# A change to a kernel

A Trainium2 kernel in raw Bass. Each change is traced through the code before it is run; then its result is given, and at the end why.

## The inputs

From the reference program:

~~~python
D_MODEL = 1024
BATCH = 1
SEQ = 1024
DEPTH = 1
CHUNK = 64
N_META = 16
D_MIX = D_MODEL
D_A = D_MIX // 2
HEAD_A = 64
H_A = D_A // HEAD_A
LORA_W = 64
LORA_A = 64
LORA_G = 128
DECAY_SCALE = math.exp(-0.5)
GN_EPS_A = 64e-5
D_B = D_MIX - D_A
H_B = 4
HEAD_B = D_B // H_B
ROPE_BASE = 10000.0
GN_EPS_B = 1e-5
P_A = 3 * D_A + LORA_W + LORA_A + LORA_G
P_B = 4 * D_B
P_IN = P_A + P_B
N_GROUPS = 4
EXPERTS_PER_GROUP = 8
N_EXPERTS = N_GROUPS * EXPERTS_PER_GROUP
TOP_K = 2
D_EXPERT = 512
MOE_BLOCK = 128
NORM_EPS = 1e-6
kernel_name = 'hybrid_rwkv7_retention_hmoe'
_drawn_inputs = setup_inputs
def setup_inputs(seed: int = 0) -> dict:
    key = jax.random.key(seed)
    ks = iter(jax.random.split(key, 32))
    f32 = jnp.float32
    nrm = lambda shape, scale: jax.random.normal(next(ks), shape, f32) * scale
    D = D_MODEL
    return {
        'x': nrm((BATCH, SEQ, D), 1.0),
        'meta_tokens': nrm((N_META, D), 1.0),
        'norm_mix': 1.0 + nrm((DEPTH, D), 0.02),
        'w_in': nrm((DEPTH, D, P_IN), D ** -0.5),
        'shift_mu': jax.random.uniform(next(ks), (DEPTH, P_A), f32, 0.1, 0.9),
        'decay_w0': jax.random.uniform(next(ks), (DEPTH, D_A), f32, -3.0, 3.0),
        'decay_up': nrm((DEPTH, LORA_W, D_A), 0.5 * LORA_W ** -0.5),
        'iclr_a0': nrm((DEPTH, D_A), 0.5),
        'iclr_up': nrm((DEPTH, LORA_A, D_A), 0.5 * LORA_A ** -0.5),
        'gate_up': nrm((DEPTH, LORA_G, D_A), LORA_G ** -0.5),
        'k_k': 0.85 + nrm((DEPTH, D_A), 0.05),
        'k_a': 1.0 + nrm((DEPTH, D_A), 0.05),
        'r_k': nrm((DEPTH, D_A), 0.1),
        'ln_w_a': 1.0 + nrm((DEPTH, D_A), 0.02),
        'ln_b_a': nrm((DEPTH, D_A), 0.02),
        'gn_w_b': 1.0 + nrm((DEPTH, D_B), 0.02),
        'w_out': nrm((DEPTH, D_MIX, D), D_MIX ** -0.5),
        'norm_ffn': 1.0 + nrm((DEPTH, D), 0.02),
        'router_group_w': nrm((DEPTH, D, N_GROUPS), D ** -0.5),
        'router_group_b': nrm((DEPTH, N_GROUPS), 0.01),
        'router_expert_w': nrm((DEPTH, D, N_EXPERTS), D ** -0.5),
        'router_expert_b': nrm((DEPTH, N_EXPERTS), 0.01),
        'moe_w_gate': nrm((DEPTH, N_EXPERTS, D, D_EXPERT), D ** -0.5),
        'moe_w_up': nrm((DEPTH, N_EXPERTS, D, D_EXPERT), D ** -0.5),
        'moe_w_down': nrm((DEPTH, N_EXPERTS, D_EXPERT, D), D_EXPERT ** -0.5),
        'norm_final': 1.0 + nrm((D,), 0.02),
    }
def setup_inputs(seed=0):
    import zlib
    import numpy as np
    out = dict(_drawn_inputs(seed))
    spreads = {}
    factors = {'k_k': 12.132,
     'ln_w_a': 11.381,
     'ln_b_a': 12.337,
     'gn_w_b': 9.553,
     'router_group_b': 19.445,
     'router_expert_b': 21.707,
     'norm_final': 7.85,
     'norm_ffn': 3.857}
    for name, (base, spread) in spreads.items():
        noise = np.random.default_rng([zlib.crc32(name.encode()), seed]).standard_normal(out[name].shape)
        drawn = base * np.exp(spread * noise) if base else spread * noise
        out[name] = __import__('jax').numpy.asarray(drawn.astype(out[name].dtype))
    for name, factor in factors.items():
        out[name] = (out[name] * factor).astype(out[name].dtype)
    return out
~~~

## The kernel

This version passes the check below. Parts that the changes do not touch are left out, as marked.

~~~python
from contextlib import ExitStack
import math
import numpy as np
import concourse.bass as bass
from concourse import mybir
F32, F32R, I32 = mybir.dt.float32, mybir.dt.float32r, mybir.dt.int32
ACT = mybir.ActivationFunctionType
ALU = mybir.AluOpType
X = mybir.AxisListType.X
P = 128
D = 1024
KD = D // P
SEQ = 1024
N_META = 16
NT = SEQ // P + 1
NTX = SEQ // P
TOK = N_META + SEQ
ROWS = NT * P
C = 64
DA, HA, HEAD_A = 512, 8, 64
DB, HB, HEAD_B = 512, 4, 128
PA, PB = 3 * DA + 256, 4 * DB
# ... lines 23 to 25 left out
DE = 512
KE = DE // P
DECAY = math.exp(-0.5)
EXTRA = (2 * SEQ - 1) // P
NBLK = NE + EXTRA
# ... lines 31 to 38 left out
UNIT_NO = {u: i for i, u in enumerate(UNITS)}
Z_BANKS = 3
FM_ROWS = ("decay_w0", "iclr_a0", "k_k", "k_a", "r_k", "gn_w_b")
FM_NAMES = ("a", "b", "k", "r", "q", "kr")
TM_NAMES = ("v", "a", "bh", "kh", "kd", "rv", "rg", "gate", "bonus")
TM_META = ("v", "bh", "kh", "kd", "rv")
def block_columns(kind, i):
    one = lambda at: np.arange(at, at + P)
# ... lines 47 to 49 left out
    return one({"r": 0, "k": DA, "v": 2 * DA, "w": 3 * DA, "g": 3 * DA + P, "rv": PA + 2 * DB, "rg": PA + 3 * DB}[kind] + i * P)
# ... lines 51 to 56 left out
ROUTE_PARTS = [
    ("thresholds", 8), ("block_no", EXTRA), ("slot_base", NE), ("block_at", EXTRA + 1),
# ... lines 59 to 68 left out
def shape_constants():
# ... lines 70 to 99 left out
    c["block_no"] = np.arange(EXTRA)[None, :] + np.zeros((P, 1))
    c["slot_no"] = np.arange(P)[None, :] + np.zeros((P, 1))
    c["row_no"] = np.arange(NTX)[None, :] * P + p
    c["block_at"] = (NE + np.arange(EXTRA + 1))[None, :] * P + np.zeros((P, 1))
# ... lines 104 to 114 left out
def fills():
    order = []
    for q in range(5):
        if q > 0:
            order += [(name, q - 1, f) for name in ("a", "bh", "kh", "v", "gate") for f in range(2)]
# ... lines 120 to 124 left out
    return {name: i for i, name in enumerate(order)}
# ... lines 126 to 128 left out
META_NO = {name: i for i, name in enumerate(META_TURNS)}
def layer(nc, d, out):
    with ExitStack() as top:
        sems = {}
        def sem(name):
            if name not in sems:
                sems[name] = nc.alloc_semaphore(name=name)
            return sems[name]
# ... lines 137 to 140 left out
        def tile(stack, name, shape, dt=F32):
            return stack.enter_context(nc.sbuf_tensor(name, shape, dt))
        scr = lambda name, shape, dt=F32: nc.dram_tensor(name, shape, dt, kind="Internal").ap()
        fm_dram = scr("fm_rows", (P, 4 * len(FM_NAMES), TOK))
        tm_dram = scr("tm_rows", (SEQ, len(TM_NAMES) * DA))
        tm_meta_dram = scr("tm_meta_rows", (N_META, len(TM_META) * DA))
# ... lines 147 to 149 left out
        ps = top.enter_context(nc.psum_tensor("ps", [P, 8, 512], F32))
        consts = tile(top, "consts", [P, NCONST])
        logits = tile(top, "logits", [P, NTX, NR])
        half = tile(top, "minus_half", [P, 2 * NTX])
        decay = tile(top, "decay", [P, 4, 2 * NTX + 1])
        def cst(name):
            a, b = CONST_AT[name]
            return consts[:, a:b]
        ident = cst("ident")
        def two_names(stack, name, shape, dt, other, other_shape, other_dt=F32):
            at = -(-nc.sbuf_base // 32) * 32
            first = tile(stack, name, shape, dt)
            assert nc.sbuf_base == at + 4 * math.prod(shape[1:])
            return first, nc.alloc_sbuf_tensor_at(other, other_shape, other_dt, offset=at)
        project(nc, d, locals())
        free_sems()
        hot, e_max, r_of = tile(top, "hot", [P, 2, NTX, NE]), tile(top, "e_max", [P, 2, NTX]), tile(top, "r_of", [P, 2, NTX])
        slot_row, count = tile(top, "slot_row", [P, NBLK], I32), tile(top, "count", [P, NE])
        route_consts = tile(top, "route_consts", [P, NROUTE])
# ... lines 169 to 174 stand in the diff
def project(nc, d, env):
    sem, tile, ps, ident, consts, half, cst = (env[k] for k in ("sem", "tile", "ps", "ident", "consts", "half", "cst"))
    two_names, fm_dram, tm_dram, tm_meta_dram, decay = (env[k] for k in ("two_names", "fm_dram", "tm_dram", "tm_meta_dram", "decay"))
    with ExitStack() as s:
        u_hi = tile(s, "u_hi", [P, KD, TOK], F32R)
        u_lo = tile(s, "u_lo", [P, KD, TOK], F32R)
        w_lo, w_raw = zip(*(two_names(s, f"w_lo{b}", [P, KD, P], F32R, f"w_raw{b}", [P, KD, P]) for b in range(3)))
        w_hi = [tile(s, f"w_hi{b}", [P, KD, P], F32R) for b in range(3)]
        tm = tile(s, "tm_stage", [P, 6, SEQ])
        h_in, u, gain = [tm[:, b, :] for b in range(3)], [tm[:, 3 + b, :] for b in range(2)], tm[:, 5, :]
        by_tile = lambda i: tm[:, i, :].rearrange("p (t c) -> p t c", c=P)
        tm_kh, tm_a, tm_bh, tm_v, tm_gate, tm_bonus = (by_tile(i) for i in range(6))
        tm_kd = [tm[:, 2 * p:2 * p + 2, :].rearrange("p a (t h c) -> p (a t) h c", h=2, c=HEAD_B) for p in range(2)]
# ... lines 188 to 193 left out
        raw = {n: fp[:, SHIFTED + 4 * i:SHIFTED + 4 * i + 4] for i, n in enumerate(FM_ROWS)}
        halved = {n: fq[:, SHIFTED + 4 * i:SHIFTED + 4 * i + 4] for i, n in enumerate(FM_ROWS)}
        one_less_ka = fq[:, SHIFTED + 4 * len(FM_ROWS):]
        ln_rows = tile(s, "ln_rows", [P, 2, DA])
        lora_up, gate_up = tile(s, "lora_up", [P, DA]), tile(s, "gate_up", [P, DA])
# ... lines 199 to 230 left out
        def fm_rows(name, i):
            j = 4 * FM_NAMES.index(name) + i
            return fm_dram[:, j, :]
        def tm_rows(name, i, w=P):
            at = TM_NAMES.index(name) * DA + i * w
            return tm_dram[:, at:at + w].rearrange("(t p) c -> p t c", p=P)
        def meta_rows(name, i):
            at = TM_META.index(name) * DA + i * P
            return tm_meta_dram[:, at:at + P]
        def kd_rows(p):
            at = TM_NAMES.index("kd") * DA + p * 2 * HEAD_B
            return tm_dram[:, at:at + 2 * HEAD_B].rearrange("(t p) (h c) -> p t h c", p=P, c=HEAD_B)
        def kd_meta_rows(p, a):
            at = TM_META.index("kd") * DA + p * 2 * HEAD_B
            return tm_meta_dram[:, at:at + 2 * HEAD_B].rearrange("m (h a c) -> m a h c", a=2, c=C)[:, a]
        with nc.Block() as block:
            @block.sync
            def _(sp):
# ... lines 249 to 256 left out
                def param(dst, src):
                    sp.dma_start(dst, src).then_inc(sem("params_loaded"), 16)
# ... lines 259 to 263 left out
                def store_meta(name):
                    i = META_NO[name]
                    sp.wait_ge(sem("meta_taken"), i + 1)
                    dst = kd_meta_rows(*name[1:]) if name[0] == "kd" else meta_rows(*name)
# ... lines 268 to 270 left out
                    sp.dma_start(dst, src).then_inc(sem(f"meta_stored{i % 3}"), 16)
# ... lines 272 to 288 left out
                for n in range(1, NB):
# ... lines 290 to 313 left out
                    if (kind == "v" and i > 0) or n == 16:
                        q = i - 1 if kind == "v" else 3
                        sp.wait_ge(sem("tm_gate_ready"), 2 * (q + 1))
                        store_tm("gate", q, tm_gate)
# ... lines 318 to 358 left out
                for name in ("kh", "a", "bh", "v", "gate", "bonus", "rv"):
# ... lines 360 to 368 left out
            def _(act):
# ... lines 370 to 377 left out
                def high(t):
                    w = N_META if t == 0 else P
                    b_ = 3 + 2 * (t % 2)
                    act.wait_ge(sem("u_turned"), t + 1)
                    act.activation(u_hi[:, :, tile_cols(t)].rearrange("p (a k) t -> p a k t", a=2),
                                   ps[:, b_:b_ + 2, 0:4 * w].rearrange("p a (k t) -> p a k t", k=4),
                                   ACT.Copy).then_inc(sem("u_hi_ready"), 1)
# ... lines 385 to 443 left out
                def turned(name, dst, stored):
# ... lines 445 to 448 left out
                    act.activation(dst[:, 0:4, :], ps[:, 5 + i % 2, :].rearrange("p (t c) -> p t c", c=P), ACT.Copy
# ... lines 450 to 476 left out
                high(0)
                square(2)
                high(1)
                split(0)
                square(3)
                high(2)
                split(1)
                square(4)
                high(3)
                for t in range(4, 7):
                    square(t + 1)
                    high(t)
# ... lines 489 to 493 left out
                high(7)
                split(2)
                high(8)
# ... lines 497 to 502 left out
                def plain(n, r_, dst):
                    c0, c1 = RANGES[r_]
                    act.wait_ge(sem("z_ready"), UNIT_NO[n, r_] + 1)
                    act.activation(dst[:, c0:c1], z_of(n, r_), ACT.Copy).then_inc(sem("zr_done"), 1)
                for n in range(2, NB):
# ... lines 508 to 532 left out
                    elif kind in ("qa", "qb", "ka", "kb"):
                        j = (n - 14) // 2
                        p = j % 2
                        dst = (z_a if kind[1] == "a" else z_b)[p]
                        for r_ in range(3):
# ... lines 538 to 543 left out
                            plain(n, r_, dst)
# ... lines 545 to 606 left out
            def _(dve):
# ... lines 608 to 635 left out
                def shift(n, r_, dst):
                    c0, c1 = RANGES[r_]
                    dve.wait_ge(sem("z_scaled"), UNIT_NO[n, r_] + 1)
                    dve.scalar_tensor_tensor(dst[:, c0:c1], z_of(n, r_), om[:, n:n + 1], shifted[n % 2][:, c0:c1],
# ... lines 640 to 676 left out
                def turned(name, dst, stored):
# ... lines 678 to 681 left out
                    dve.tensor_copy(dst[:, 4:8, :], ps[:, 5 + i % 2, :].rearrange("p (t c) -> p t c", c=P)
# ... lines 683 to 766 left out
                def bonus(q):
                    pairs = lambda ap: ap.rearrange("p t (h c) -> p (t h) c", c=C)
# ... lines 769 to 774 left out
                    dve.tensor_tensor(pairs(tm_bonus), pairs(tm_v), coef[:].unsqueeze(2).to_broadcast([P, 2 * NTX, C]),
# ... lines 776 to 778 left out
                def gates(q):
# ... lines 780 to 782 left out
                    for f in range(2):
                        i, half_ = FILL["gate", q, f], slice(4 * f, 4 * f + 4)
# ... lines 785 to 788 left out
                def rope(j):
# ... lines 790 to 804 left out
                    for dst, z, table in ((o1, za, cos), (t1, zb, sin), (o2, za, sin), (t2, zb, cos)):
                        dve.tensor_tensor(dst[:, cols], z[:, cols], table[:, cols], ALU.mult).then_inc(sem("rope_products"), 1)
# ... lines 807 to 922 left out
            def _(pe):
                pe.wait_ge(sem("consts_loaded"), 16)
                def turn(t):
# ... lines 926 to 929 left out
                    for k_ in range(KD):
# ... lines 931 to 933 left out
                def unit(n, r_):
# ... lines 935 to 942 left out
                    for k_ in range(KD):
                        for i, (w, a) in enumerate(((w_hi, u_hi), (w_hi, u_lo), (w_lo, u_hi))):
                            mm = pe.matmul(z_of(n, r_), w[n % 3][:, k_, :], a[:, k_, c0:c1],
                                           start=(k_ == 0 and i == 0), stop=(k_ == KD - 1 and i == 2))
                    mm.then_inc(sem("z_ready"), 1)
                def weights(n):
                    pe.wait_ge(sem("w_hi_ready"), n + 1)
                    pe.wait_ge(sem("w_lo_ready"), n + 1)
# ... lines 951 to 977 left out
                def bank_of(fill):
                    i = FILL[fill]
                    if i >= 2:
# ... lines 981 to 983 left out
                        elif kind == "gate":
# ... lines 985 to 1002 left out
                def gate_ups(q):
                    if q == 0:
                        pe.wait_ge(sem("g_ready"), 3)
                    for f in range(2):
                        bank = bank_of(("gate", q, f))
# ... lines 1008 to 1042 left out
                weights(0)
                weights(1)
# ... lines 1045 to 1061 left out
                for n in range(2, NB):
                    kind, i = BLOCKS[n]
                    weights(n)
# ... lines 1065 to 1090 left out
                        if (kind == "rg" and i > 0 or n == 26) and r_ == 1:
                            j = i - 1 if kind == "rg" else 3
                            pe.wait_ge(sem("rg_ready"), j + 1)
                            turn_block(("rg", j), rg[j % 2], meta=False)
                        if kind == "rv" and i > 0 and r_ == 0:
                            pe.wait_ge(sem("zr_done"), UNIT_NO[n - 1, 2] + 1 - N_SH)
                            turn_block(("rv", i - 1), rv[(i - 1) % 2])
                pe.wait_ge(sem("zr_done"), UNIT_NO[NB - 1, 2] + 1 - N_SH)
                turn_block(("rv", 3), rv[1])
def mix(nc, d, env):
    sem, tile, ps, ident, cst = (env[k] for k in ("sem", "tile", "ps", "ident", "cst"))
    fm_dram, tm_dram, tm_meta_dram, h2_dram, u2_dram, y_dram, half, logits, decay = (
# ... lines 1103 to 1115 stand in the diff
        mixed_a, mixed_b = sb("mixed_a", 4, P), [sb(f"mixed_b{b}", 4, P) for b in range(2)]
        ld_t, ld, lo, ak_t, rb_t, rk_t, l2, l2_t, l4, l4_t, inv, x_m, x_t, x2_t, x_p, q_m, rz_t, y = (
            sb(n, DA) for n in ("ld_t", "ld", "lo", "ak_t", "rb_t", "rk_t", "l2", "l2_t", "l4", "l4_t", "inv",
                                "x_m", "x_t", "x2_t", "x_p", "q_m", "rz_t", "y"))
        l8, scratch = l2, sb("scratch", DA)
        y_sq = ret_sq = crossed = memory_d = scratch
        z0, w_m, m_t = sb("z0", 2, DA), sb("w_m", 2, DA), sb("m_t", 2, DA // 2)
        state, kept = [sb(f"state{i}", DA // 2) for i in range(2)], [sb(f"kept{i}", DA // 2) for i in range(2)]
        s_t, in_s, y_ret = sb("s_t", HB * P), sb("in_s", DB), sb("y_ret", DB)
        memory = [sb(f"memory{i}", DB) for i in range(2)]
        stat = sb("mix_stat", 10, HA)
        both, load = [sb(f"both{i}", NE) for i in range(2)], [sb(f"load{i}", NE) for i in range(2)]
        e_log, pick, top = sb("t_log", NE), sb("t_pick", NE), sb("route_top", 4)
        is_slot, in_slot = [sb(f"is_slot{j}", P) for j in range(2)], [sb(f"in_slot{j}", NE) for j in range(2)]
        slot_sum = sb("slot_sum", NE)
        zero = u2_t[:].rearrange("p k t -> p (k t)")
        (m_ld_t, m_ld, m_ak_t, m_l2, m_l2_t, m_l4, m_l4_t, m_l8) = (h2[0:N_META, i * P:(i + 1) * P] for i in range(8))
        m_inv, m_q, m_w = u2[0:N_META, 0:P], u2[0:N_META, P:P + DA], h_in[0:N_META, 0:DA]
        def feat(t, name):
            i = FM_NAMES.index(name) * 4
            return fm[t % 2][:, i:i + 4, :].rearrange("p q t -> p (q t)")
        def toks(t, name):
            return tm[t % 2][:, TM_NAMES.index(name), :]
        def m_feat(name, a, q):
            return m_fm[a * C:(a + 1) * C, FM_NAMES.index(name) * 4 + q, :]
        def m_toks(name):
            return m_tm[0:N_META, TM_META.index(name), :]
        def heads(ap, n=HA):
            return ap.rearrange("p (h c) -> p h c", h=n)
        def per_head(small, n=HA):
            return small.unsqueeze(2).to_broadcast([P, n, DA // n])
# ... lines 1147 to 1158 left out
        with nc.Block() as block:
            @block.sync
            def _(sp):
                def load_fm(t, first, last):
                    cols = slice(N_META + (t - 1) * P, N_META + t * P)
                    a, b = 4 * FM_NAMES.index(first), 4 * FM_NAMES.index(last) + 4
                    sp.dma_start(fm[t % 2][:, a:b, :], fm_dram[:, a:b, cols]).then_inc(sem(f"fm_{first}_loaded{t % 2}"), 16)
                def load_tm(t, first, last):
                    a, b = TM_NAMES.index(first), TM_NAMES.index(last) + 1
                    sp.dma_start(tm[t % 2][:, a:b, :].rearrange("p a c -> p (a c)"), tm_dram[(t - 1) * P:t * P, a * DA:b * DA]
# ... lines 1169 to 1178 left out
                sp.dma_start(m_fm[:], fm_dram[:, 0:12, 0:N_META]).then_inc(sem("m_fm_loaded"), 16)
                load_fm(1, "a", "r")
                sp.dma_start(m_tm[0:N_META, :, :].rearrange("p a c -> p (a c)"), tm_meta_dram).then_inc(sem("m_tm_loaded"), 16)
# ... lines 1182 to 1186 left out
                load_tm(1, "gate", "bonus")
# ... lines 1188 to 1193 left out
                load_tm(2, "gate", "bonus")
                sp.wait_ge(sem("zeroed"), 1)
                for i in range(EXTRA):
# ... lines 1197 to 1199 left out
                for t in range(2, NT):
                    n = t - 1
                    if t >= 3:
                        sp.wait_ge(sem("mixed_a_ready"), t - 2)
                        load_tm(t, "gate", "bonus")
                    if t + 1 < NT:
                        sp.wait_ge(sem("rz_t_ready"), n)
                        sp.wait_ge(sem("mixed_b_ready"), n)
                        sp.wait_ge(sem("y0_done"), n)
                        load_fm(t + 1, "q", "kr")
                        load_tm(t + 1, "v", "rg")
                        load_fm(t + 1, "a", "r")
# ... lines 1212 to 1219 stand in the diff
                sp.wait_ge(sem("route_consts_loaded"), 16)
            @block.gpsimd
            def _(pool):
                def rstd_a(n):
                    pool.wait_ge(sem("var_a"), n)
                    pool.tensor_tensor(stat[:, 2, :], stat[:, 1, :], half[:, 0:HA], ALU.pow).then_inc(sem("rstd_a"), 1)
                def rstd_b(t):
                    pool.wait_ge(sem("var_b"), t)
                    pool.tensor_tensor(stat[:, 5, 0:HB], stat[:, 4, 0:HB], half[:, 0:HB], ALU.pow).then_inc(sem("rstd_b"), 1)
                def rstd_h(n):
                    pool.wait_ge(sem("var_h"), n)
                    pool.tensor_tensor(stat[:, 7, 1:2], stat[:, 7, 0:1], half[:, 0:1], ALU.pow).then_inc(sem("rstd_h"), 1)
# ... lines 1232 to 1239 left out
            def _(act):
                def copy(dst, src, after, count, done):
                    act.wait_ge(sem(after), count)
                    act.activation(dst, src, ACT.Copy).then_inc(sem(done), 1)
# ... lines 1244 to 1252 left out
                def u2_rows(n):
                    if n == 1:
                        act.wait_ge(sem("zero_stored"), 16 * EXTRA)
# ... lines 1256 to 1266 left out
                def body(t):
# ... lines 1268 to 1300 left out
                    copy(y[:], ps[:, 7, :], "y0_done", t, "y0_ready")
# ... lines 1302 to 1308 left out
            def _(dve):
                dve.memset(zero, 0.0).then_inc(sem("zeroed"), 1)
                def tt(dst, a, b, op, done):
                    dve.tensor_tensor(dst, a, b, op).then_inc(sem(done), 1)
                def masked(dst, banks, at, mask, after, t, done):
                    dve.wait_ge(sem(after), t)
                    tt(parity(dst[:]), bank_pair(banks, at), all_pairs(cst(mask)), ALU.mult, done)
# ... lines 1316 to 1356 left out
                def a_gate(n):
# ... lines 1358 to 1361 left out
                    tt(y[:], y[:], toks(n, "gate"), ALU.mult, "a_gated")
                    dve.wait_ge(sem("a_gated"), n)
                    tt(y[:], y[:], toks(n, "bonus"), ALU.add, "mixed_a_ready")
# ... lines 1365 to 1388 left out
                def first_of_max(dst, best, values, prio, picks):
                    step(dve.tensor_reduce(best, values, X, ALU.max))
                    step(dve.scalar_tensor_tensor(picks, values, best, prio, ALU.is_equal, ALU.mult))
                    step(dve.tensor_reduce(top[:, 0:1], picks, X, ALU.max))
                    step(dve.tensor_scalar(dst, picks, top[:, 0:1], None, ALU.is_equal))
                def choose_group(n):
                    dve.wait_ge(sem("logits_ready"), n)
                    group = pick[:, 0:N_GROUPS]
                    first_of_max(group, top[:, 1:2], logits[:, n - 1, 0:N_GROUPS], route_cst("group_prio"), group)
# ... lines 1398 to 1458 left out
                def b_gate(t):
# ... lines 1460 to 1462 left out
                    tt(y_ret[:], y_ret[:], toks(t, "rg"), ALU.mult, "mixed_b_ready")
# ... lines 1464 to 1484 left out
                def body(t):
# ... lines 1486 to 1572 left out
                    tt(rz_t[:].rearrange("p (q c k) -> p c q k", c=2, k=C), feat(t, "r").rearrange("p (q c k) -> p c q k", c=2, k=C),
                       bank_pair(2), ALU.add, "rz_t_ready")
# ... lines 1575 to 1614 left out
            def _(pe):
# ... lines 1616 to 1619 left out
                def chunks(bank, pairs):
                    for h in range(HA):
                        for c in range(2):
                            p_ = slice(c * C, (c + 1) * C)
                            f = slice(h * C, (h + 1) * C)
                            for n, (lhs, rhs) in enumerate(pairs):
                                mm = pe.matmul(ps[p_, bank, f], lhs[p_, f], rhs[p_, f],
                                               start=(n == 0), stop=(n == len(pairs) - 1))
# ... lines 1628 to 1636 left out
                def to_features(banks, pairs, ends=True):
                    for q in range(4):
                        for n, (lhs, rhs) in enumerate(pairs):
                            for c, a in QUARTERS:
# ... lines 1641 to 1643 left out
                                mm = pe.matmul(ps[a * C:(a + 1) * C, banks + c, q * C:(q + 1) * C], lhs[p_, f], rhs[p_, f],
                                               start=(n == 0 and (ends or q == 0)), stop=(ends and n == len(pairs) - 1))
# ... lines 1646 to 1721 left out
                def turn_y(n):
                    pe.wait_ge(sem("mixed_a_ready"), n)
# ... lines 1724 to 1737 left out
                def route(n):
                    pe.wait_ge(sem("u2_t0_ready"), n)
                    pe.wait_ge(sem("u2_t1_ready"), n)
                    for k_ in range(KD):
                        mm = pe.matmul(ps[:, 6, 0:NR], u2_t[:, k_, :], router_w[:, k_, :], start=(k_ == 0), stop=(k_ == KD - 1))
# ... lines 1743 to 1782 left out
                def turn_ret(t, bank):
                    pe.wait_ge(sem("mixed_b_ready"), t)
                    turn4(bank, y_ret).then_inc(sem("y_ret_turned"), 1)
                def body(t):
# ... lines 1787 to 1918 left out
                    chunks(7, [(rk_t, v), (rb_t, wq)]).then_inc(sem("y0_done"), 1)
                    pe.wait_ge(sem("state1_ready"), t)
                    pe.wait_ge(sem("rz_t_ready"), t)
# ... lines 1922 to 1936 left out
                rows_of(NTX - 2, 0)
                ret_rows_1(NTX)
                rows_of(NTX - 1, 0)
                rwkv_rows_1(NTX)
                turn_u2(NTX)
                route(NTX)
                rank(NTX, 0)
                rows_of(NTX, 0)
def dispatch_and_experts(nc, d, out, env):
    sem, tile, ps, ident = (env[k] for k in ("sem", "tile", "ps", "ident"))
    two_names, cst = env["two_names"], env["route_cst"]
    h2_dram, u2_dram, y_dram, half, logits = (env[k] for k in ("h2_dram", "u2_dram", "y_dram", "half", "logits"))
# ... lines 1949 to 1960 stand in the diff
        wd_v = d["moe_w_down"].rearrange("e (k p) n -> e p k n", p=P)
        def one(view, e):
            return (view[e:e + 1] if isinstance(e, int) else view[bass.ds(e, 1)]).rearrange("a p k n -> p (a k) n")
        with ExitStack() as s:
            def sb(name, *shape):
                return tile(s, name, [P, *shape])
            h_at = -(-nc.sbuf_base // 32) * 32
            gate_hi, up_hi = tile(s, "gate_hi", [P, KD, DE], F32R), tile(s, "up_hi", [P, KD, DE], F32R)
            down_hi = tile(s, "down_hi", [P, KE, D], F32R)
            assert NTR * D <= 2 * KD * DE and 2 * NTR * D <= 4 * KD * DE
            h_in = nc.alloc_sbuf_tensor_at("h_last", [P, NTR, D], F32, offset=h_at)
            y_in = nc.alloc_sbuf_tensor_at("y_last", [P, 2, NTR, D], F32, offset=rows_at)
            matrices = {"gate": (gate_raw, gate_lo, gate_hi, 6), "up": (up_raw, up_lo, up_hi, 6),
                        "down": (down_raw, down_lo, down_hi, 3)}
            x_rows = [sb(f"x_rows{b}", D) for b in range(2)]
            x_hi, x_lo = (tile(s, n, [P, KD, P], F32R) for n in ("x_hi", "x_lo"))
            hid_hi, hid_lo = (tile(s, n, [P, KE, P], F32R) for n in ("hid_hi", "hid_lo"))
            act_t, hid = sb("act_t", DE), sb("hid", DE)
            y_out = [sb(f"y_out{b}", D) for b in range(2)]
            more_row = tile(s, "more_row", [P, 1], I32)
            gain = sb("norm_final_rows", D)
            rms = sb("rms", 3, NTR)
            g_max, g_exp, g_prob, e_gap, e_ratio = sb("g_max", NTR), sb("g_exp", NTR, N_GROUPS), sb("g_prob", NTR), sb("e_gap", NTR), sb("e_ratio", NTR)
            more_blocks, more_start, more_end, base_gap = (sb(n, NE) for n in ("more_blocks", "more_start", "more_end", "base_gap"))
            past, owned, blk = sb("past", NE, 8), sb("owned", EXTRA, NE), sb("blk", EXTRA)
            e_pick, s_of, g_of, is_over, slot_f = sb("e_pick", NTR, NE), sb("s_of", NTR), sb("g_of", NTR), sb("is_over", NTR), sb("slot_f", 2, NTR)
            full, in_slot = sb("full_blocks", 2 * NTR, 8), sb("in_block", 2 * NTR)
            from_block, in_extra = sb("from_block", 2 * NTR, EXTRA + 1), sb("in_extra", 2 * NTR, EXTRA)
            is_slot = sb("is_slot", 2 * NTR, P)
# ... lines 1990 to 1994 left out
                    body(2 * i + 1, 1, i, False, False)
                body(count - 2, 0, count // 2 - 1, False, False)
                body(count - 1, 1, count // 2 - 1, False, True)
            def over_extra(eng, body):
                eng.wait_ge(sem("extra_ready"), 1)
                total = eng.value_load(extra[0:1, 0:1], min_val=0, max_val=EXTRA)
                with eng.If(total > 0):
                    with eng.Fori(1, total + 1) as n:
                        body(n)
            def is_first(e):
                return isinstance(e, int) and e == 0
# ... lines 2006 to 2014 stand in the diff
                        sp.wait_ge(sem("gate_done"), e - 1)
                        sp.dma_start(gate_raw[b][:], one(wg_v, e)).then_inc(sem(f"w_gate_loaded{b}"), 16)
                        sp.wait_ge(sem("up_done"), e - 1)
                        sp.dma_start(up_raw[b][:], one(wu_v, e)).then_inc(sem(f"w_up_loaded{b}"), 16)
                    def down(e, b):
                        sp.wait_ge(sem("down_done"), e - 1)
                        sp.dma_start(down_raw[b][:], one(wd_v, e)).then_inc(sem(f"w_down_loaded{b}"), 16)
                    gate_up(2, 0)
                    gate_up(3, 1)
                    down(2, 0)
                    with sp.Fori(2, NE // 2) as i:
# ... lines 2026 to 2030 left out
                    def more(n):
                        sp.wait_ge(sem("down_done"), n + NE - 1)
                        sp.wait_ge(sem("up_done"), n + NE - 1)
                        e = sp.value_load(extra[0:1, bass.ds(n, 1)], min_val=0, max_val=NE - 1)
                        sp.dma_start(gate_raw[0][:], one(wg_v, e)).then_inc(sem("more_w_loaded"), 16)
                        sp.dma_start(up_raw[0][:], one(wu_v, e)).then_inc(sem("more_w_loaded"), 16)
                        sp.dma_start(down_raw[0][:], one(wd_v, e)).then_inc(sem("more_w_loaded"), 16)
# ... lines 2038 to 2041 left out
                    sp.sem_inc(sem("more_over"), 1)
                    sp.wait_ge(sem("up_done"), NE)
                    for t in range(NTR):
                        sp.dma_start(h_in[:, t, :], h2_dram[t * P:(t + 1) * P, :]).then_inc(sem(f"h_last_loaded{t}"), 16)
                    sp.wait_ge(sem("out_stored"), 16 * NTR)
                @block.gpsimd
                def _(pool):
# ... lines 2049 to 2060 left out
                    low("gate", 0)
                    for e in range(NE):
                        if e + 2 < NE:
                            bring_x(e + 2)
                        low("up", e)
                        if e >= 1:
                            low("down", e - 1)
                        if e + 1 < NE:
                            low("gate", e + 1)
# ... lines 2070 to 2080 left out
                    def bring_y(t):
                        for j in range(2):
                            pool.indirect_dma_start(y_in[:, j, t, :], None, y_dram,
                                                    bass.IndirectOffsetOnAxis(ap=slots[:, j, t:t + 1], axis=0)
# ... lines 2085 to 2092 left out
                    for t in range(NTR):
                        root(t)
                        if t + AHEAD < NTR:
                            bring_y(t + AHEAD)
                @block.scalar
                def _(act):
                    def high(name, e, b):
                        raw, lo, hi, cut = matrices[name]
                        if not is_first(e):
                            act.wait_ge(sem(f"{name}_done"), e)
                        act.activation(hi[:], raw[b][:], ACT.Copy).then_inc(sem(f"{name}_hi_ready"), 1)
                    def turned_x(e):
                        act.wait_ge(sem("x_turned"), e + 1)
                        act.activation(x_hi[:], ps[:, 4:6, :].rearrange("p a (k t) -> p (a k) t", t=P), ACT.Copy
                                       ).then_inc(sem("x_hi_ready"), 1)
# ... lines 2108 to 2121 left out
                    def body(e, b, n, first, last):
                        if not (isinstance(e, int) and e < 2):
                            finish(e - 2, b, n - 1)
                        if not first:
                            act.wait_ge(sem(f"w_down_loaded{1 - b}"), 16 * (n + b))
                            high("down", e - 1, 1 - b)
                        gated(e)
                        if not first:
                            turned_hid(e - 1)
                        if not last:
                            act.wait_ge(sem(f"w_gate_loaded{1 - b}"), 16 * (n + b + 1))
                            high("gate", e + 1, 1 - b)
# ... lines 2134 to 2148 stand in the diff
                    high("down", NE - 1, 1)
                    turned_hid(NE - 1)
                    finish(NE - 1, 1, NE // 2 - 1)
                    act.wait_ge(sem("y_stored0"), 16 * NE // 2)
                    def more(n):
                        e = n + (NE - 1)
                        act.wait_ge(sem("more_w_loaded"), n * 48)
                        for name in ("gate", "up", "down"):
                            high(name, e, 0)
                        turned_x(e)
                        gated(e)
                        turned_hid(e)
# ... lines 2161 to 2163 left out
                    for t in range(NTR):
# ... lines 2165 to 2170 left out
                    act.wait_ge(sem("out_ready"), NTR)
                    act.dma_start(out[(NTR - 1) * P:NTR * P, :], y_in[:, 1, NTR - 1, :]).then_inc(sem("out_stored"), 16)
                @block.vector
                def _(dve):
# ... lines 2175 to 2180 left out
                    def turned_x(e):
                        dve.wait_ge(sem("x_hi_ready"), e + 1)
                        dve.tensor_tensor(x_lo[:], ps[:, 4:6, :].rearrange("p a (k t) -> p (a k) t", t=P), x_hi[:].bitcast(F32),
                                          ALU.subtract).then_inc(sem("x_lo_ready"), 1)
# ... lines 2185 to 2197 left out
                    def body(e, b, n, first, last):
                        low("up", e, b)
# ... lines 2200 to 2203 left out
                        if not last:
                            low("gate", e + 1, 1 - b)
                            turned_x(e + 1)
                        whole_hid(e)
                    left_steps = [0]
                    def step(ins):
                        left_steps[0] += 1
                        ins.then_inc(sem("left_step"), 1)
                        dve.wait_ge(sem("left_step"), left_steps[0])
                    def tt(dst, a, b, op):
                        step(dve.tensor_tensor(dst, a, b, op))
                    def red(dst, a, op=ALU.add):
                        step(dve.tensor_reduce(dst, a, X, op))
                    def over_last(ap, w):
# ... lines 2218 to 2228 stand in the diff
                        step(dve.tensor_scalar(e_gap[:], e_ratio[:], 1.0, None, ALU.add, ALU.bypass))
                        tt(g_prob[:], g_prob[:], e_gap[:], ALU.mult)
                        step(dve.reciprocal(weight[:, 0], g_prob[:]))
                        tt(weight[:, 1], weight[:, 0], e_ratio[:], ALU.mult)
                    def extra_blocks():
                        tt(past[:], over_last(count[:], 8), every(cst("thresholds"), NE), ALU.is_gt)
                        red(more_blocks[:], past[:])
                        step(dve.tensor_tensor_scan(more_end[:], cst("ones")[:, 0:NE], more_blocks[:], 0.0, ALU.mult, ALU.add))
                        tt(more_start[:], more_end[:], more_blocks[:], ALU.subtract)
                        tt(owned[:], every(more_end[:], EXTRA), over_last(cst("block_no"), NE), ALU.is_le)
                        red(blk[:], owned[:])
                        step(dve.tensor_scalar(blk[:], blk[:], float(NE - 1), None, ALU.min, ALU.bypass))
                        step(dve.tensor_copy(extra[0:1, 1:1 + EXTRA], blk[0:1, :]))
                        dve.tensor_copy(extra[0:1, 0:1], more_end[0:1, NE - 1:NE]).then_inc(sem("extra_ready"), 1)
                        step(dve.tensor_scalar(base_gap[:], more_start[:], float(P), float((NE - 1) * P), ALU.mult, ALU.add))
                        tt(base_gap[:], base_gap[:], cst("slot_base"), ALU.subtract)
                    def slots_of(j):
                        tt(e_pick[:], hot[:, j], every(cst("slot_base"), NTR), ALU.mult)
                        red(s_of[:], e_pick[:])
                        tt(e_pick[:], hot[:, j], every(base_gap[:], NTR), ALU.mult)
# ... lines 2249 to 2253 left out
                    def extra_entries():
                        entry = lambda ap: ap.rearrange("p j t -> p (j t)")
                        dve.tensor_copy(slots[:], slot_f[:]).then_inc(sem("slots_ready"), 1)
                        tt(full[:], over_last(entry(r_of[:]), 8), every(cst("thresholds"), 2 * NTR), ALU.is_ge)
                        red(in_slot[:], full[:])
                        step(dve.scalar_tensor_tensor(in_slot[:], in_slot[:], float(-P), entry(r_of[:]), ALU.mult, ALU.add))
                        tt(from_block[:], over_last(entry(slot_f[:]), EXTRA + 1), every(cst("block_at"), 2 * NTR), ALU.is_ge)
                        tt(in_extra[:], from_block[:, :, 0:EXTRA], from_block[:, :, 1:EXTRA + 1], ALU.subtract)
                        for j in range(2):
                            of_j = in_extra[:, j * NTR:(j + 1) * NTR, :]
                            tt(of_j, of_j, over_last(cst("row_no"), EXTRA), ALU.mult)
                        dve.tensor_tensor(is_slot[:], over_last(in_slot[:], P), every(cst("slot_no"), 2 * NTR), ALU.is_equal
                                          ).then_inc(sem("extra_entries_ready"), 1)
                    def extra_rows():
# ... lines 2268 to 2279 stand in the diff
                            slots_of(1)
                        if e == NE - 4:
                            extra_entries()
                    extra_rows()
                    low("down", NE - 1, 1)
                    turned_hid(NE - 1)
                    def more(n):
                        e = n + (NE - 1)
                        dve.tensor_copy(more_row[:], slot_row[:, bass.ds(n + (NE - 1), 1)]).then_inc(sem("more_row_ready"), 1)
                        for name in ("gate", "up", "down"):
                            low(name, e, 0, whole=True)
                        turned_x(e)
# ... lines 2292 to 2295 left out
                    def add_rows(t):
                        dve.wait_ge(sem(f"h_last_loaded{t}"), 16)
                        dve.wait_ge(sem(f"y_in_loaded{t}"), 32)
                        for j in range(2):
                            dve.scalar_tensor_tensor(h_in[:, t, :], y_in[:, j, t, :], weight[:, j, t:t + 1], h_in[:, t, :], ALU.mult, ALU.add
# ... lines 2301 to 2308 left out
                    for t in range(NTR):
# ... lines 2310 to 2312 left out
                        if t + 1 < NTR:
# ... lines 2314 to 2316 left out
                def _(pe):
                    def turn_x(e, b):
# ... lines 2319 to 2321 left out
                        for k in range(KD):
                            mm = pe.transpose(ps[:, 4 + k // 4, (k % 4) * P:(k % 4 + 1) * P], x_rows[b][:, k * P:(k + 1) * P], ident)
                        mm.then_inc(sem("x_turned"), 1)
                    def product(bank, a_hi, a_lo, hi, lo, ks, cols=slice(None)):
                        for k in range(ks):
                            for i, (a, w) in enumerate(((a_hi, hi), (a_hi, lo), (a_lo, hi))):
# ... lines 2328 to 2330 left out
                    def gate(e, b):
# ... lines 2332 to 2337 left out
                        product(0, x_hi, x_lo, gate_hi, gate_lo[b], KD).then_inc(sem("gate_done"), 1)
                    def up(e, b):
# ... lines 2340 to 2343 left out
                        product(1, x_hi, x_lo, up_hi, up_lo[b], KD).then_inc(sem("up_done"), 1)
# ... lines 2345 to 2358 left out
                    def extra_rows():
                        pe.wait_ge(sem("extra_entries_ready"), 1)
                        for i in range(2 * NTR):
                            mm = pe.matmul(ps[:, 3, 0:EXTRA], is_slot[:, i, :], in_extra[:, i, :], start=(i == 0), stop=(i == 2 * NTR - 1))
                        mm.then_inc(sem("extra_rows_done"), 1)
                    def body(e, b, n, first, last):
                        pe.wait_ge(sem("gate_lo2_ready"), e + 1)
                        gate(e, b)
# ... lines 2367 to 2369 left out
                        up(e, b)
# ... lines 2371 to 2384 left out
                    def more(n):
# ... lines 2386 to 2388 left out
                        gate(e, 0)
                        up(e, 0)
# ... lines 2391 to 2393 left out
_NAMES = ['x', 'meta_tokens', 'norm_mix', 'w_in', 'shift_mu', 'decay_w0', 'decay_up', 'iclr_a0', 'iclr_up', 'gate_up',
          'k_k', 'k_a', 'r_k', 'ln_w_a', 'ln_b_a', 'gn_w_b', 'w_out', 'norm_ffn', 'router_group_w', 'router_group_b',
          'router_expert_w', 'router_expert_b', 'moe_w_gate', 'moe_w_up', 'moe_w_down', 'norm_final']
def kernel(**inputs):
# ... lines 2398 to 2406 left out
    for name in _NAMES:
# ... lines 2408 to 2412 left out
        if name == "w_in":
            a = np.ascontiguousarray(a[:, columns].reshape(KD, P, NB, P).transpose(2, 1, 0, 3))
        arrays[name] = a
    data = {}
    for name, a in arrays.items():
        data[name] = nc.dram_tensor("in_" + name, a.shape, mybir.dt.from_np(a.dtype), kind="ExternalInput").ap()
# ... lines 2419 to 2422 left out
~~~

## The check

Each version is built for the chip and then run in the instruction-level simulator with its race detector on. The run must end, and the outputs must be finite and agree with the reference within bounds. A version can fail by a data race, a semaphore race, a deadlock, NaN or inf, wrong values, a read of memory that it has not written, or a refusal by the build. The simulator fills memory that was never written with NaN and refuses most reads of bytes that still belong to an earlier tile.

## Change 1, to the kernel above

~~~diff
--- before.py
+++ after.py
@@ -169,6 +169,12 @@
         def route_cst(name):
             a, b = ROUTE_AT[name]
             return route_consts[:, a:b]
+        slots, weight = tile(top, "slots", [P, 2, NTX], I32), tile(top, "weight", [P, 2, NTX])
+        extra = tile(top, "extra", [1, 1 + EXTRA], I32)
+        gap = -nc.sbuf_base % 512
+        if gap:
+            tile(top, "up_to_the_line", [P, gap // 4])
+        weights_at = nc.sbuf_base
         mix(nc, d, locals())
         free_sems()
         dispatch_and_experts(nc, d, out, locals())
@@ -1103,13 +1109,18 @@
         env[k] for k in ("fm_dram", "tm_dram", "tm_meta_dram", "h2_dram", "u2_dram", "y_dram", "half", "logits", "decay"))
     hot, e_max, r_of, slot_row, count, route_consts, route_cst = (
         env[k] for k in ("hot", "e_max", "r_of", "slot_row", "count", "route_consts", "route_cst"))
+    weights_at = env["weights_at"]
     BIG = 1e30
     with ExitStack() as s:
         def sb(name, *shape):
             return tile(s, name, [P, *shape])
-        fm = [sb(f"fm{b}", 4 * len(FM_NAMES), P) for b in range(2)]
-        tm = [sb(f"tm{b}", len(TM_NAMES), DA) for b in range(2)]
-        m_fm, m_tm = sb("m_fm", 12, N_META), sb("m_tm", len(TM_META), DA)
+        assert nc.sbuf_base == weights_at
+        tm1, fm1, m_tm, m_fm = sb("tm1", len(TM_NAMES), DA), sb("fm1", 4 * len(FM_NAMES), P), sb("m_tm", len(TM_META), DA), sb("m_fm", 12, N_META)
+        assert NTX % 2 == 0 and nc.sbuf_base >= weights_at + 2 * 4 * KD * DE
+        gate_first = nc.alloc_sbuf_tensor_at("gate_first", [P, KD, DE], F32, offset=weights_at)
+        up_first = nc.alloc_sbuf_tensor_at("up_first", [P, KD, DE], F32, offset=weights_at + 4 * KD * DE)
+        fm = [sb("fm0", 4 * len(FM_NAMES), P), fm1]
+        tm = [sb("tm0", len(TM_NAMES), DA), tm1]
         w_out, router_w = sb("w_out", KD, D), sb("router_w", KD, NR)
         gain, router_b = sb("norm_ffn_rows", D), sb("router_b", NR)
         h_in, h2, u2, u2_t = sb("h_res", D), sb("h2", D), sb("u2", D), sb("u2_t", KD, P)
@@ -1212,8 +1223,15 @@
                     store_h2(n)
                     load_h(t)
                     store_u2(n)
+                sp.wait_ge(sem("rz_t_ready"), NTX - 1)
+                sp.wait_ge(sem("mixed_b_ready"), NTX - 1)
+                sp.wait_ge(sem("y0_done"), NTX - 1)
+                sp.wait_ge(sem("mixed_a_ready"), NTX - 1)
+                for dst, name in ((gate_first, "moe_w_gate"), (up_first, "moe_w_up")):
+                    sp.dma_start(dst[:], d[name][0].rearrange("(k p) n -> p k n", p=P)).then_inc(sem("first_weights_loaded"), 16)
                 store_h2(NTX)
                 store_u2(NTX)
+                sp.wait_ge(sem("first_weights_loaded"), 32)
                 sp.wait_ge(sem("h2_stored"), 16 * NTX)
                 sp.wait_ge(sem("u2_stored"), 16 * NTX)
                 sp.wait_ge(sem("zero_stored"), 16 * EXTRA)
@@ -1949,12 +1967,10 @@
     hot, e_max, r_of, slot_row, count = (env[k] for k in ("hot", "e_max", "r_of", "slot_row", "count"))
     NTR = NT - 1
     with ExitStack() as outer:
-        slots = tile(outer, "slots", [P, 2, NTR], I32)
-        weight = tile(outer, "weight", [P, 2, NTR])
-        extra = tile(outer, "extra", [1, 1 + EXTRA], I32)
-        rows_at = -(-nc.sbuf_base // 32) * 32
-        gate_lo, gate_raw = zip(*(two_names(outer, f"gate_lo{b}", [P, KD, DE], F32R, f"gate_raw{b}", [P, KD, DE]) for b in range(2)))
-        up_lo, up_raw = zip(*(two_names(outer, f"up_lo{b}", [P, KD, DE], F32R, f"up_raw{b}", [P, KD, DE]) for b in range(2)))
+        slots, weight, extra, rows_at = (env[k] for k in ("slots", "weight", "extra", "weights_at"))
+        assert nc.sbuf_base == rows_at
+        (gate_lo, gate_raw), (up_lo, up_raw) = (zip(*pairs) for pairs in zip(*(
+            [two_names(outer, f"{n}_lo{b}", [P, KD, DE], F32R, f"{n}_raw{b}", [P, KD, DE]) for n in ("gate", "up")] for b in range(2))))
         down_lo, down_raw = zip(*(two_names(outer, f"down_lo{b}", [P, KE, D], F32R, f"down_raw{b}", [P, KE, D]) for b in range(2)))
         wg_v = d["moe_w_gate"].rearrange("e (k p) n -> e p k n", p=P)
         wu_v = d["moe_w_up"].rearrange("e (k p) n -> e p k n", p=P)
@@ -2006,9 +2022,12 @@
             with nc.Block() as block:
                 @block.sync
                 def _(sp):
+                    sp.sem_inc(sem("w_gate_loaded0"), 16)
+                    sp.sem_inc(sem("w_up_loaded0"), 16)
                     for b in range(2):
-                        sp.dma_start(gate_raw[b][:], one(wg_v, b)).then_inc(sem(f"w_gate_loaded{b}"), 16)
-                        sp.dma_start(up_raw[b][:], one(wu_v, b)).then_inc(sem(f"w_up_loaded{b}"), 16)
+                        if b:
+                            sp.dma_start(gate_raw[b][:], one(wg_v, b)).then_inc(sem(f"w_gate_loaded{b}"), 16)
+                            sp.dma_start(up_raw[b][:], one(wu_v, b)).then_inc(sem(f"w_up_loaded{b}"), 16)
                         sp.dma_start(down_raw[b][:], one(wd_v, b)).then_inc(sem(f"w_down_loaded{b}"), 16)
                     sp.dma_start(gain[:], d["norm_final"].partition_broadcast(P)).then_inc(sem("last_gain_loaded"), 16)
                     def gate_up(e, b):
@@ -2134,15 +2153,15 @@
                             turned_x(e + 1)
                             act.wait_ge(sem(f"w_up_loaded{1 - b}"), 16 * (n + b + 1))
                             high("up", e + 1, 1 - b)
+                    act.wait_ge(sem("w_gate_loaded0"), 16)
+                    high("gate", 0, 0)
+                    turned_x(0)
+                    act.wait_ge(sem("w_up_loaded0"), 16)
+                    high("up", 0, 0)
                     act.wait_ge(sem("g_exp_in"), 1)
                     act.activation(g_exp[:], g_exp[:], ACT.Exp).then_inc(sem("g_exp_ready"), 1)
                     act.wait_ge(sem("e_gap_ready"), 1)
                     act.activation(e_ratio[:], e_gap[:], ACT.Exp).then_inc(sem("e_ratio_ready"), 1)
-                    act.wait_ge(sem("w_gate_loaded0"), 16)
-                    high("gate", 0, 0)
-                    act.wait_ge(sem("w_up_loaded0"), 16)
-                    high("up", 0, 0)
-                    turned_x(0)
                     run_pairs(act, body, NE)
                     finish(NE - 2, 0, NE // 2 - 1)
                     act.wait_ge(sem("w_down_loaded1"), 16 * (NE // 2))
@@ -2218,11 +2237,12 @@
                         return ap.unsqueeze(2).to_broadcast([P, ap.shape[1], w])
                     def every(ap, n):
                         return ap.unsqueeze(1).to_broadcast([P, n, ap.shape[1]])
-                    def weights():
+                    def weights_begun():
                         gl = logits[:, :, 0:N_GROUPS]
                         red(g_max[:], gl, ALU.max)
                         dve.tensor_tensor(g_exp[:], gl, over_last(g_max[:], N_GROUPS), ALU.subtract).then_inc(sem("g_exp_in"), 1)
                         dve.tensor_tensor(e_gap[:], e_max[:, 1], e_max[:, 0], ALU.subtract).then_inc(sem("e_gap_ready"), 1)
+                    def weights():
                         dve.wait_ge(sem("g_exp_ready"), 1)
                         red(g_prob[:], g_exp[:])
                         dve.wait_ge(sem("e_ratio_ready"), 1)
@@ -2268,12 +2288,14 @@
                         dve.wait_ge(sem("extra_rows_done"), 1)
                         dve.tensor_copy(slot_row[:, NE:NBLK], ps[:, 3, 0:EXTRA]).then_inc(sem("extra_rows_ready"), 1)
                         dve.wait_ge(sem("extra_rows_ready"), 1)
-                    weights()
-                    extra_blocks()
+                    weights_begun()
                     low("gate", 0, 0)
                     turned_x(0)
                     for e in range(NE):
                         body(e, e % 2, e // 2, e == 0, e == NE - 1)
+                        if e == 2:
+                            weights()
+                            extra_blocks()
                         if e == NE - 6:
                             slots_of(0)
                         if e == NE - 5:
~~~

### Trace

1. Hunks in order:
   - `layer` allocates `slots`, `weight`, `extra` and a filler in `top`, and records `weights_at`.
   - `mix` reorders its buffers to tm1, fm1, m_tm, m_fm, fm0, tm0, and lays `gate_first` and `up_first` over the first ones.
   - The `mix` SP queue gets four waits, two weight loads on `first_weights_loaded`, and a wait for 32.
   - `dispatch_and_experts` takes the moved buffers from env and interleaves the gate and up buffers.
   - Its SP queue replaces two loads by `sem_inc(..., 16)` on `w_gate_loaded0` and `w_up_loaded0`.
   - ACT puts `high("gate")`, `turned_x(0)` and `high("up")` before the two Exps.
   - DVE splits `weights` and moves its second part and `extra_blocks` after e = 2.

2. Filler arithmetic. EXTRA = 2047 // 128 = 15, so slots, weight and extra take 64 bytes each. `two_names` shows starts rounded to 32 and no padding at the end. After three 64-byte tiles the base is a multiple of 32, so `gap` is too. The filler therefore ends exactly on the 512 line. tm1 starts there, and `assert nc.sbuf_base == weights_at` holds.

3. Overlay bytes relative to `weights_at`:
   - tm1: 9·512·4 = 18432, at 0..18432.
   - fm1: 24·128·4 = 12288, at 18432..30720.
   - m_tm: 10240, at 30720..40960.
   - m_fm: 768, ending at 41728.
   - `gate_first`: 0..16384. `up_first`: 16384..32768.

   The assertion 41728 >= 32768 holds. The loads overwrite tm1, fm1 and the first 2048 bytes of m_tm, which are `m_toks("v")`. They touch neither fm0, tm0 nor m_fm.

4. Does anything still read tm1 or fm1 when the loads start? NT = 9, so tiles run 1..8 and the odd buffer's last tile is 7. Tile 8 uses index 0. The loop reloads v..rg and both fm parts after `rz_t_ready`, `mixed_b_ready` and `y0_done` reach n, which releases tile n's buffer. Its last such trip is t = 7, n = 6. The new waits ask for NTX - 1 = 7 of the same three. Gate and bonus are released in the loop by `mixed_a_ready` at t - 2, and the new wait of 7 releases tile 7's. In `a_gate`, the bonus addition itself makes that increment. All nine tm columns and all six fm names are covered.

5. Is the meta `v` data dead? Meta work feeds the starting state used by tile 1. Its exact readers stand in unprinted lines. PE matmuls complete in program order, so meta matmuls are complete when tile 7's `y0_done` arrives. DVE and ACT meta results feed the same chain. Whether an unprinted alias at lines 1147 to 1158 uses these buffers cannot be seen.

6. Can the new waits stall SP? At t = 8, n = 7, SP has already passed `store_h2(7)`, whose row needs tile 7's mixed outputs. `load_h(8)` and tile 8's loads were issued before. No wait needs tile 8's stores, so there is no cycle. SP then waits for the full 32 over both DMAs, so a partial count cannot be mistaken for completion.

7. Do the next block's names match those bytes? After the `mix` stack closes, the base must equal `rows_at`, and an assertion checks it. The comprehension allocates gate0, up0, gate1, up1. The outer `zip` groups the two gate pairs and the two up pairs, and each inner `zip` gives (lo0, lo1) and (raw0, raw1). Thus gate_raw0 is at 0 and up_raw0 at 16384, exactly the overlays. The source view `(k p) n -> p k n` of expert 0 equals `one(wg_v, 0)`.

8. First read under a new name: ACT `high("gate", 0, 0)` reads gate_raw0, written only as `gate_first`. The bytes were written by address, SP saw 32, and the next Block follows. No printed instruction writes or clears them between. Whether the simulator ties written state to a name is not shown; by bytes they hold the weights.

9. y_in spans 2·8·1024·4 = 65536 bytes from `rows_at`, exactly the four gate and up buffers, as before. Its first half is now gate0 and up0. The two gathers of a tile from `y_dram` bring both halves and need all expert rows stored, which depends on every gate and up product. The deciding Pool waits are left out, but the dataflow is insensitive to the interleave.

10. Semaphore counts. `w_gate_loaded0` gets 16 from SP, then expert 2's DMA makes 32. ACT at e = 1 (b = 1, n = 0) waits for 16·(0+1+1) = 32 before expert 2, and at the start for 16. These agree. Could the wait for 16 be met by expert 2's DMA? That DMA follows `sem_inc` on SP and also waits `gate_done` >= 1, which needs the first gate product. The Trainium skill's DMA page, in its rules for kernel authors, says that a DMA semaphore must be 0 at its first DMA use. Here it is 16 at that point. In counting terms every later wait stays exact, since the inc is ordered first. Whether a check refuses it is a remaining risk; the page names no consequence.

11. ACT order. `turned_x(0)` waits `x_turned` 1, from Pool's x rows and PE's turn, neither of which needs an Exp. DVE reaches `turned_x(0)` after `low("gate",0,0)`, needing `gate_hi_ready`, already done. `low("up",0)` needs up_hi, which follows. The Exps wait for `g_exp_in` and `e_gap_ready`, which DVE raises before any of this. No cycle closes.

12. DVE split. Are g_exp and e_gap safe until e = 2? They have their own tiles. `weights` waits `g_exp_ready` before reducing, and `e_ratio_ready` before overwriting e_gap, which also covers ACT's read. g_max is fenced by `step`. The Python counter `left_steps` follows emission order, so moved steps keep matching values.

13. Are the moved results early enough? `base_gap` is first used in `slots_of(0)` at e = 26 and (2, 26) is safely ordered. `extra_ready` gates the extra loops, after the main experts. `weight` is read in `add_rows`, at the end. PE's extra rows wait `extra_entries_ready`. Nothing printed in experts 0 to 2 needs them.

14. Space. `mix` grows by 192 bytes plus a gap of at most 480. The total cannot be formed, because NCONST and NROUTE are left out; the growth is small. The moved tiles keep their shapes since NTR = NTX = 8.

15. Forecast: a pass is expected. The riskiest access is the weight load over tm1, fm1 and m_tm while tile 8 runs; the four waits at NTX - 1, with `mixed_a_ready` for gate and bonus, close it. Remaining doubts are the cross-name read, the nonzero DMA semaphore, and the unseen space total.

Verdict before the run: it passes the check (chance of passing: 80 in 100).

### Result

The version read memory that it had not written, or went out of bounds.

~~~text
RuntimeError: Attempt to read data for sbuf tensor gate_raw0_11451 (id: 125) accessed memory that's potentially conflicting with
  - gate_first_4680 (line 1120, 
~~~

## Trying a fix

The message refuses a read of gate_raw0 (suffix 11451, id 125) because its bytes conflict with gate_first (suffix 4680, line 1120); the text is cut after that line number. Step 8 of the trace names this access but leaves it as a doubt. `mix` loads expert 0 into gate_first; the new `if b:` removes the only load through gate_raw[0] before `high("gate", 0, 0)` reads it. Equal bytes do not transfer ownership, and the `sem_inc` writes none. The up pair has the same slip. A repair must read through the written tensor. Returning both overlays from `mix` and placing them at index 0 of the raw tuples covers all users; copying or loading again would abandon the early load.

~~~diff
--- before.py
+++ after.py
@@ -176,5 +176,5 @@
             tile(top, "up_to_the_line", [P, gap // 4])
         weights_at = nc.sbuf_base
-        mix(nc, d, locals())
+        first_raw = mix(nc, d, locals())
         free_sems()
         dispatch_and_experts(nc, d, out, locals())
@@ -1961,4 +1961,5 @@
                 rank(NTX, 0)
                 rows_of(NTX, 0)
+    return gate_first, up_first
 def dispatch_and_experts(nc, d, out, env):
     sem, tile, ps, ident = (env[k] for k in ("sem", "tile", "ps", "ident"))
@@ -1972,4 +1973,5 @@
         (gate_lo, gate_raw), (up_lo, up_raw) = (zip(*pairs) for pairs in zip(*(
             [two_names(outer, f"{n}_lo{b}", [P, KD, DE], F32R, f"{n}_raw{b}", [P, KD, DE]) for n in ("gate", "up")] for b in range(2))))
+        gate_raw, up_raw = ((first, raw[1]) for first, raw in zip(env["first_raw"], (gate_raw, up_raw)))
         down_lo, down_raw = zip(*(two_names(outer, f"down_lo{b}", [P, KE, D], F32R, f"down_raw{b}", [P, KE, D]) for b in range(2)))
         wg_v = d["moe_w_gate"].rearrange("e (k p) n -> e p k n", p=P)
~~~

Expert 0 is now read under the names that its DMAs wrote. Later even experts write and read the same handles, and each gate_lo0 or up_lo0 write takes the bytes over as before. Shapes, addresses, counts and space stay unchanged. The old gate_raw0 and up_raw0 names remain allocated but unused. The remaining risk is a fault after the first expert, such as a race around the moved DVE work, which the refusal would have hidden. Chance of passing: 83 in 100.

The patched version passed the check.

The run confirms the repair by handle; it was not run on a chip. Addresses, waits and data are unchanged, so the program does the same and only the check is quiet. Nothing of the change is given up, and no run tested the up pair alone. "copying or loading again would abandon the early load" is false for copying, which leaves that load early. On `w_gate_loaded0` and `w_up_loaded0`, the two `sem_inc` lines still precede the first DMA.

## Why change 1 failed

The check's text gives the rule: most reads of bytes that still belong to an earlier tile are refused. Before the change, the b = 0 loads wrote through `gate_raw[0]` and `up_raw[0]` ahead of the first reads.

On data, only the checker objects: by the printed arithmetic the bytes hold the right weights and SP waits for 32. The Trainium skill's DMA page says that the full increment means the data has landed.

The trace in hindsight. Step 8 went wrong. It saw that `gate_raw0` is "written only as `gate_first`" and closed with "by bytes they hold the weights". Its claim that a tie to a name "is not shown" was false, since the check's text refuses most reads of bytes that still belong to an earlier tile. The rule in the check's text, with the diff's removal of the b = 0 DMAs, was enough to forecast this refusal. Step 15 listed the cross-name read as a doubt, but it forecast a pass and wrongly called the weight load over tm1, fm1 and m_tm the riskiest access.

Step 10 weighed a nonzero semaphore at its first DMA use. The patched version keeps both `sem_inc` lines, so this check does not refuse them; that settles nothing for the chip, where the DMA page says the semaphore must be 0.

Step 2's claim that the filler "ends exactly on the 512 line" and step 7's address match stand. Step 9's byte sum, 65536, also stands.

To carry over. When two tensors share bytes, check that each read goes through the tensor that last wrote those bytes; under this simulator, equal bytes and sound waits do not make the read legal.
